# A change to a kernel

A Trainium2 kernel in raw Bass. Each change is traced through the code before it is run; then its result is given, and at the end why.

## The inputs

From the reference program:

~~~python
D_MODEL = 1024
BATCH = 1
SEQ = 1024
DEPTH = 1
GRID_W = 64
CTX_LEN = 256
MLA_HEADS = 8
QK_NOPE = 128
QK_ROPE = 64
V_DIM = 128
Q_LORA = 384
KV_LORA = 256
ROPE_BASE = 10000.0
ROPE_PAIRS = QK_ROPE // 4
Q_BLOCK = 128
ATTN_SCALE = (QK_NOPE + QK_ROPE) ** -0.5
MLA_WIDTH = MLA_HEADS * V_DIM
ML_HEADS = 4
ML_INNER = 1024
ML_HEAD_DIM = ML_INNER // ML_HEADS
QKV_BLOCK = 4
QKV_NBLK = ML_INNER // QKV_BLOCK
CONV_W = 5
CHUNK = 128
N_EXPERTS = 16
EXPERT_FF = 1024
CAP_FACTOR = 2
EPS = 1e-6
IN_SIZES = (Q_LORA, KV_LORA, QK_ROPE, ML_INNER, ML_INNER, D_MODEL, D_MODEL)
IN_DIM = Q_LORA + KV_LORA + QK_ROPE + 2 * ML_INNER + 2 * D_MODEL
DEPTH_2 = 2
D_MIX = D_MODEL
W_F = D_MIX // 4
W_ATT = D_MIX // 4
W_CONV = D_MIX // 4
W_POOL = D_MIX // 4
HEAD_DIM = 64
N_HEADS = W_ATT // HEAD_DIM
N_KV_HEADS = N_HEADS // 2
GQA = N_HEADS // N_KV_HEADS
KV_DIM = N_KV_HEADS * HEAD_DIM
ATT_SCALE = HEAD_DIM ** -0.5
ROPE_FREQS = HEAD_DIM // 4
ROPE_THETA = 10000.0
F_HEADS = 4
def setup_inputs(seed=0):
    out = dict(first_inputs(seed))
    for name, value in second_inputs(seed + 1).items():
        if name != "x":
            out[name + "_2"] = value
    return out
def setup_inputs(seed=0):
    import zlib
    import numpy as np
    out = dict(_drawn_inputs(seed))
    spreads = {}
    factors = {'ctx': 5.923,
     'c_ctx': 4.805,
     'b_mod': 3.984,
     'norm1': 8.0,
     'q_norm': 8.0,
     'w_uq': 4.228,
     'kv_norm': 8.0,
     'conv_b': 8.0,
     'ml_norm': 8.0,
     'ml_skip': 8.0,
     'norm2': 8.0,
     'final_norm': 2.93,
     'ctx_2': 8.0,
     'c_ctx_2': 6.458,
     'b_mod_2': 2.769,
     'q_gain_2': 23.506,
     'k_gain_2': 23.594,
     'conv_b_2': 42.648,
     'pool_scale_2': 10.571}
    for name, (base, spread) in spreads.items():
        noise = np.random.default_rng([zlib.crc32(name.encode()), seed]).standard_normal(out[name].shape)
        drawn = base * np.exp(spread * noise) if base else spread * noise
        out[name] = __import__('jax').numpy.asarray(drawn.astype(out[name].dtype))
    for name, factor in factors.items():
        out[name] = (out[name] * factor).astype(out[name].dtype)
    return out
~~~

## The kernel

This version passes the check below. Parts that the changes do not touch are left out, as marked.

~~~python
from contextlib import ExitStack
import numpy as np
import concourse.bass as bass
from concourse import mybir
F32 = mybir.dt.float32
FR = mybir.dt.float32r
I32 = mybir.dt.int32
U32 = mybir.dt.uint32
ALU = mybir.AluOpType
ACT = mybir.ActivationFunctionType
AX = mybir.AxisListType
ds = bass.ds
P = 128
BANK = 512
D = 1024
KD = D // P
N_LAT, N_CTX = 1024, 256
N_ALL = N_CTX + N_LAT
LT, CT = N_LAT // P, N_CTX // P
NT = LT + CT
# ... lines 21 to 23 left out
HEADS, NOPE, ROPE, VD = 8, 128, 64, 128
# ... lines 25 to 29 left out
ML_HEADS, DH = 4, 256
# ... lines 31 to 34 left out
PA_NORM1, PA_QN, PA_KVN, PA_CB, PA_MLN, PA_SKIP, PA_CW, PA_BM = 0, 8, 11, 13, 21, 29, 37, 77
PB_C, PB_NORM, PB_PS, PB_CB, PB_CW, PB_QG, PB_KG = 0, 32, 48, 52, 56, 68, 70
# ... lines 37 to 39 left out
T_Q, T_K, T_V, T_ZA, T_UF, T_ZF, T_B, T_C, T_H, T_ZC, T_UP, T_ZP = 0, 2, 3, 4, 6, 8, 10, 12, 14, 16, 18, 20
# ... lines 41 to 82 left out
class Phase(ExitStack):
    def __init__(self, nc, tag, to=None):
        super().__init__()
        self.nc, self.tag, self.sems, self.to = nc, tag, [], to
# ... lines 87 to 90 left out
    def sem(self, name):
        self.sems.append(self.nc.alloc_semaphore(f"{self.tag}_{name}"))
        return self.sems[-1]
# ... lines 94 to 103 left out
        self.eng, self.sem, self.n, self.base = eng, sem, 0, 0
# ... lines 105 to 109 left out
    last = len(pairs) - 1
# ... lines 111 to 124 left out
    cols = slice(c * BANK, (c + 1) * BANK)
# ... lines 126 to 134 left out
def modulation(nc, g):
    io = g.io
    NB = 4
    with Phase(nc, "mod") as ph:
# ... lines 139 to 162 left out
        w_in = [ph.sem(f"w_in{j}") for j in range(NB)]
# ... lines 164 to 169 left out
        with nc.Block(no_gpsimd_drain=True) as block:
# ... lines 171 to 210 left out
            def _(pe):
# ... lines 212 to 216 left out
                def columns(j):
                    pe.wait_ge(row_copied, j + 1)
                    for n in range(4):
                        at = 4 * j + n
# ... lines 221 to 540 left out
HALF_RING, HIGH_RING, QUARTERS = 4, 3, 3
# ... lines 542 to 546 left out
def first_order():
    order = [("q", m) for m in range(QL)] + [("kv", m) for m in range(KL)] + [("kr", 0)]
    gate = [(name, t) for t in range(KD) for name in ("z", "gml", "gmla")]
# ... lines 550 to 553 left out
FIRST = first_order()
AT = {tile: i for i, tile in enumerate(FIRST)}
FIRST_COL = {"q": 0, "kv": COL_KV, "xm": COL_XM, "z": COL_Z, "gml": COL_GML, "gmla": COL_GMLA}
MOD_BLOCKS = [(0, n, (0,)) for n in range(4, 12)] + [(1, n, (0, 1)) for n in range(6)] + \
# ... lines 558 to 586 left out
def mod_source(io, n):
    src, at, _ = MOD_BLOCKS[n]
# ... lines 589 to 593 left out
def project_first(nc, g):
# ... lines 595 to 597 left out
    with Phase(nc, "in", g.carry) as ph:
        raw, raw_in = g.raw, g.raw_in
        wh, wl = ph.sb("wh", [P, HIGH_RING, KH, P], FR), ph.sb("wl", [P, HIGH_RING, KH, P], FR)
        at = HALF_RING * (KD // 2) * P
# ... lines 602 to 604 left out
        ssq, sz, sg, so = (g.scratch[:, n * N_LAT:(n + 1) * N_LAT] for n in range(4))
# ... lines 606 to 609 left out
        mw = g.scratch[:, 14 * BANK:(14 + 2 * QUARTERS) * BANK].rearrange("p (q k n) -> p q k n", q=QUARTERS, k=2)
# ... lines 611 to 615 left out
        norm = TurnedRows(nc, g, ph, [(g.io["ctx"], CT // 2, 1, 0), (g.io["x"], LT // 2, 0, N_CTX)],
                          g.pa[:, PA_NORM1:PA_NORM1 + KD], g.mod1, 0, KD, g.scratch, g.tail[:], tp, ps[:, 1, 2, 0:P], loads=False)
# ... lines 618 to 624 stand in the diff
                 "s1_done", "s1_out", "so_ready", "bias_in", "bias_used", "quarter", "mod_ready",
                 "row_ready", "dve_step", "gates_full", "grow_ready", "gt_full", "mul_step")
        (high, low, used, ex_full, ex_dve, ex_act, cs_in, zeroed, sq_taken, sums_ready, root_ready, lat_done,
         kpe_ready, kpe_high, tap, conv_done, xc_done, gated, x_out, s1_done, s1_out, so_ready, bias_in, bias_used,
# ... lines 629 to 631 left out
        n_tiles = len(FIRST)
# ... lines 633 to 637 left out
        def pieces(i):
            ctx = [(slice(0, N_CTX), ps[:, i % 2, 2, 0:N_CTX])] if len(chunks_of(FIRST[i][0])) == 3 else []
# ... lines 640 to 642 left out
        def multiplied(eng, i):
            eng.wait_ge(used, 2 * i + 2)
        def evicted(eng, tile):
            eng.wait_ge(freed[AT[tile] % 2], AT[tile] // 2 + 1)
        with nc.Block(no_gpsimd_drain=True) as block:
            @block.sync
            def _(sp):
# ... lines 650 to 657 left out
                def quarter_in(u):
# ... lines 659 to 666 left out
                    sp.dma_start(mw[:, u % QUARTERS], src[:, 2 * q:2 * q + 2, :]).then_inc(w_got[u % QUARTERS], 16)
                sp.wait_ge(zeroed, 1)
                at = 0
# ... lines 670 to 813 left out
            def _(act):
# ... lines 815 to 830 left out
                def silu(t):
# ... lines 832 to 834 left out
                    else:
                        act.wait_ge(gated, t)
# ... lines 837 to 840 left out
                def evict(i):
# ... lines 842 to 851 left out
                    elif name == "xm":
                        if t == 0:
                            act.wait_ge(zeroed, 4)
                        else:
                            act.wait_ge(gated, t)
# ... lines 857 to 861 left out
                    else:
                        dst = {"z": sz, "gml": sg, "gmla": so}[name]
                        if t and name == "z":
# ... lines 865 to 870 stand in the diff
                def roots():
# ... lines 872 to 893 left out
                for i, (name, t) in enumerate(FIRST):
# ... lines 895 to 900 stand in the diff
                        roots()
# ... lines 902 to 906 left out
                    if i == GATES_OUT:
                        act.wait_ge(gated, KD)
# ... lines 909 to 916 left out
            def _(dve):
# ... lines 918 to 924 left out
                def mod_quarter(u):
# ... lines 926 to 932 left out
                    for k in range(2):
                        for s in conds:
                            a = accs[n % 3][:, s, :]
                            if len(conds) == 1 or s == 0:
                                mstep.eng.wait_ge(mul_step, mstep.n) if mstep.n else None
# ... lines 938 to 968 left out
                def key_rope():
                    dve.wait_ge(cs_in, 32)
                    t1 = sqt[:, 0:N_LAT]
# ... lines 972 to 1005 left out
                for i, (name, t) in enumerate(FIRST):
# ... lines 1007 to 1025 left out
                    if i == GATES_OUT + 2:
                        dve.wait_ge(gt_full, 1)
                        for c, (c0, cn) in enumerate(ALL_CHUNKS):
                            tiles = gacc[:, 0:4 * 96].rearrange("p (q n) -> p q n", n=96)[:, 0:cn // P, 32 * c:32 * c + 16]
                            dve.tensor_tensor(g.gts[:, c0 // P:(c0 + cn) // P, :], tiles,
                                              g.bg[:].rearrange("p (o n) -> p o n", o=1).to_broadcast([P, cn // P, 16]), ALU.add)
def wait_count(eng, sem, count):
    if not isinstance(count, int) or count > 0:
        eng.wait_ge(sem, count)
def head_weights(sp, g, head):
    q_cols = g.io["w_uq"].rearrange("(k p) n -> p k n", p=P)
    kv_cols = g.io["w_ukv"].rearrange("(k p) n -> p k n", p=P)
    mine = QK if head % 2 == 0 else NOPE
    sp.dma_start(g.wq[:, :, 0:mine], q_cols[:, :, ds(head * QK, mine)]).then_inc(g.wt_in, 16)
# ... lines 1040 to 1046 stand in the diff
        wq, wkv = g.wq, g.wkv
        qh, qlo = ph.sb("qh", [P, 2, N_LAT], FR), ph.sb("qlo", [P, 2, N_LAT], FR)
# ... lines 1049 to 1056 left out
        xc, s1 = ph.sb("xc", [P, 2, N_LAT]), ph.sb("s1", [P, 2, N_LAT])
        at = 4 * N_LAT + N_ALL
        cat = g.pre[:, at:at + 4 * HALF].rearrange("p (q d n) -> p q d n", q=2, d=2)
        rowb = g.pre[0:48, at + 4 * HALF:at + 4 * HALF + 2 * P].rearrange("p (s n) -> p s n", s=2)
# ... lines 1061 to 1070 left out
        ph.sems += [g.wt_in, g.so_out, *g.row_out]
# ... lines 1072 to 1077 left out
        inv_ready, p_ready = ph.sem("inv_ready"), ph.sem("p_ready")
        p_turned = ph.sem("p_turned")
# ... lines 1080 to 1086 stand in the diff
         back_in, row_ready, rows_out) = (ph.sem(n) for n in names)
        GATE_IN, INPUT_IN, BACK, TOPS, BEGIN, COLT = 1, 2, 3, (4, 5), 8, (10, 11, 12, 13)
        SPARE = slice(3 * P, 4 * P)
        forth, flipped = slice(0, HALF), slice(HALF, P)
        def serial(head, t):
            return head * LT + t if isinstance(head, int) and head < 2 and head * LT + t <= COLT[-1] else None
        def tile_rows(ap, d):
            return ap[..., d * HALF:d * HALF + NT * ML_HEADS]
        ROPE_USE, ROT_USE, TURN = 0, 4, 3
# ... lines 1096 to 1098 left out
        GROUPS = [(0, 4), (4, 4), (8, 2)]
        HALVES = [slice(c * BANK, (c + 1) * BANK) for c in range(2)]
# ... lines 1101 to 1117 left out
        def over_heads(eng, body):
            for j in range(2):
                body(j, j, j == 0)
            with eng.Fori(0, HEADS // 2 - 1) as i:
                for j in range(2):
                    body(2 * i + 2 + j, j, False)
        def stores_done(eng):
            eng.wait_ge(g.so_out, 16 * KD)
            for r in g.row_out:
                eng.wait_ge(r, 16 * len(MOD_BLOCKS))
        with nc.Block(no_gpsimd_drain=True) as block:
            @block.sync
            def _(sp):
                def load(head, j, first):
# ... lines 1132 to 1135 left out
                    if first:
                        sp.dma_start(cos[:], io["t_cos"]).then_inc(cs_in, 16)
                        sp.dma_start(sin[:], io["t_sin"]).then_inc(cs_in, 16)
                        stores_done(sp)
                        for s in range(2):
# ... lines 1141 to 1150 stand in the diff
                        for d in range(2):
                            sp.dma_start(g.rows_dram[q, d].rearrange("c h t -> (c h) t"),
                                         rowx[d * HALF + CT * ML_HEADS:d * HALF + NT * ML_HEADS, q, :]).then_inc(rows_out, 16)
                for head in range(HEADS):
# ... lines 1155 to 1158 left out
                sp.wait_ge(back_in, 32)
                sp.wait_ge(gg_done, 1)
# ... lines 1161 to 1192 stand in the diff
                gv = g.gts[:].rearrange("p u (d q h) -> p q d u h", d=2, q=2)
                for q in range(2):
                    pool.tensor_copy(cat[:, q, :, 0:NT * ML_HEADS].rearrange("p d (u h) -> p d u h", h=ML_HEADS),
# ... lines 1196 to 1203 stand in the diff
                    b, earlier = use(head, j, n)
# ... lines 1205 to 1268 left out
                def turn(head, j, t, c, more=None):
                    def make(b):
                        t0, tn = GROUPS[c]
# ... lines 1272 to 1316 left out
            def _(act):
# ... lines 1318 to 1350 left out
                def copy_turned(head, j, t, c):
                    t0, tn = GROUPS[c]
# ... lines 1353 to 1387 left out
            def _(dve):
# ... lines 1389 to 1491 left out
                def copy_last(head, j, t, first=False):
                    t0, tn = GROUPS[TURN - 1]
# ... lines 1494 to 1526 left out
G_G, G_EM, G_WK, G_KEEP = range(4)
# ... lines 1528 to 1534 left out
def mlstm(nc, g):
    io = g.io
    with Phase(nc, "mls", g.carry) as ph:
# ... lines 1538 to 1558 left out
        m_in = [ph.sem(f"m_in{j}") for j in range(2)]
# ... lines 1560 to 1603 left out
        with nc.Block(no_gpsimd_drain=True) as block:
            @block.sync
            def _(sp):
                for head in range(ML_HEADS):
# ... lines 1608 to 1611 left out
                    if head >= 2:
                        sp.wait_ge(x1_done, (head - 1) * NO)
                    for d in range(2):
                        sp.dma_start(mrow[:, j, d, :].rearrange("p (c t) -> p c t", t=P), spread(g.rows_dram[0, d, :, head])).then_inc(m_in[j], 16)
                    if head:
# ... lines 1617 to 1622 stand in the diff
                    out_weights(sp, g, k)
            @block.gpsimd
            def _(pool):
                def decay(gm):
                    head, m = divmod(gm, NO)
                    if head < ML_HEADS:
                        _, d, c = step_of(m)
                        if m == 0:
                            pool.wait_ge(m_in[head % 2], 32 * (head // 2 + 1))
                        if gm >= 4:
                            pool.wait_ge(e_done, gm - 3)
                        pool.tensor_tensor(x1[:, gm % 4, :], mrow[:, head % 2, d, c * P:(c + 1) * P], g.causal[:, d, :],
                                           ALU.add).then_inc(x1_done, 1)
                def add(head, m):
                    _, d, c = step_of(m)
                    pool.wait_ge(h_out, head * NO + m + 1)
                    dst = g.hs[:, c, head * DH:(head + 1) * DH]
                    pool.tensor_tensor(dst, dst, ho[:, m % 4, :], ALU.add).then_inc(added, 1)
# ... lines 1641 to 1643 left out
                for head in range(ML_HEADS):
                    pool.wait_ge(w_in, 32 * (head + 1))
# ... lines 1646 to 1649 left out
                    for m in range(NO):
# ... lines 1651 to 1658 left out
                        pool.tensor_tensor(pm[:, gm % 4, :], e[:, gm % 4, :], s[:, c, :], ALU.mult).then_inc(p_ready, 1)
# ... lines 1660 to 1664 left out
            def _(pe):
# ... lines 1666 to 1689 left out
                def output(head, m):
                    u, d, c = step_of(m)
                    gm = head * NO + m
                    pe.wait_ge(p_ready, gm + 1)
# ... lines 1694 to 1700 left out
                for head in range(ML_HEADS):
                    pe.wait_ge(g.m_in, 48 * (head + 1))
# ... lines 1703 to 1715 left out
            def _(act):
# ... lines 1717 to 1719 left out
                def weigh(head, n):
                    if n < NU:
# ... lines 1722 to 1725 left out
                        act.activation(vw[:, gn % 4, :], v[:, tile_of(u, d), :], ACT.Copy,
                                       scale=g.cols[:, head, tile_of(u, d), G_WK, d:d + 1]).then_inc(vw_ready, 1)
                def exp(head, m):
                    if m < NO:
                        u, d, _ = step_of(m)
                        gm = head * NO + m
                        act.wait_ge(x1_done, gm + 1)
                        if gm >= 4:
                            act.wait_ge(p_ready, gm - 3)
                        act.activation(e[:, gm % 4, :], x1[:, gm % 4, :], ACT.Exp, scale=-1.0,
                                       bias=g.cols[:, head, tile_of(u, d), G_G, d:d + 1]).then_inc(e_done, 1)
                def leave(head, m):
                    _, d, c = step_of(m)
# ... lines 1739 to 1745 stand in the diff
                        dst = ho[:, m % 4, :]
                        if ga >= 4:
                            act.wait_ge(added, ga - 3)
                    act.activation(dst, H[:, d, 0:DH], ACT.Copy, scale=dn[:, gm % 4, 2:3]).then_inc(h_out, 1)
# ... lines 1750 to 1788 left out
            def _(dve):
# ... lines 1790 to 1816 left out
                for head in range(ML_HEADS):
# ... lines 1818 to 1822 left out
                    for m in range(NO):
                        carry(head, m + CTX_U)
# ... lines 1825 to 1833 stand in the diff
    io = g.io
    with Phase(nc, "mrg", g.carry) as ph:
        w = g.w_out
        wr = ph.sb("wr", [P, KD, N_EXP])
        g1, a2, b2, n2 = (ph.sb(n, [P, D]) for n in ("g1", "a2", "b2", "n2"))
# ... lines 1839 to 1841 left out
        mt = ph.sb("mt", [P, 2, KD, P])
# ... lines 1843 to 1851 left out
        at = ph.ps("at", [P, BANK])
        x_in = [ph.sem(f"x_in{j}") for j in range(2)]
        stored = [ph.sem(f"stored{j}") for j in range(2)]
        g1_in, loaded, rms_var, rms_root, rms_inv = (ph.sem(n) for n in ("g1_in", "loaded", "rms_var", "rms_root", "rms_inv"))
        scaled, hs_turned, gated, summed, summed_halves = (ph.sem(n) for n in ("scaled", "hs_turned", "gated", "summed", "summed_halves"))
        multiplied, x1_done, squared, var_done, root_done = (ph.sem(n) for n in (
            "multiplied", "x1_done", "squared", "var_done", "root_done"))
# ... lines 1859 to 1862 left out
        halves = [slice(0, BANK), slice(BANK, D)]
        with nc.Block(no_gpsimd_drain=True) as block:
            @block.sync
            def _(sp):
                def rows_in(n):
                    if n >= 2:
                        sp.wait_ge(stored[n % 2], 32 * (n // 2))
# ... lines 1870 to 1903 stand in the diff
                for j in range(2):
                    pool.wait_ge(stored[j], 16 * LT)
            @block.tensor
            def _(pe):
                def turn_hs(n):
                    if n < LT:
                        if n >= 4:
                            pe.wait_ge(h2t_done, 2 * (n - 3))
                        for b in range(2):
                            pe.wait_ge(scaled, 2 * n + b + 1)
                            if n:
                                pe.wait_ge(gated, 2 * n)
                            for k in range(4):
                                mm = pe.transpose(tp[:, b, k * P:(k + 1) * P],
                                                  hs[:, n, (4 * b + k) * P:(4 * b + k + 1) * P], g.ident[:])
                            mm.then_inc(hs_turned, 1)
                def multiply(n):
                    if n >= 2:
                        pe.wait_ge(x1_done, n - 1)
                    j = n % 2
                    for k in range(KD):
# ... lines 1925 to 1928 left out
                        for c in range(2):
                            cols = slice(c * BANK, (c + 1) * BANK)
                            nc.tensor.matmul(acc[:, j, c, :], mh[:, j, k], wh[:, k, cols], start=k == 0, stop=False)
                            nc.tensor.matmul(acc[:, j, c, :], ml[:, j, k], wh[:, k, cols], start=False, stop=False)
# ... lines 1933 to 1938 stand in the diff
                            logits_of(n - 2)
# ... lines 1940 to 1943 left out
                def turn_rows(n):
                    pe.wait_ge(h2_done, n + 1)
                    pe.wait_ge(h2t_done, 2 * n)
                    pe.wait_ge(gated, 2 * min(n + 4, LT))
# ... lines 1948 to 1957 left out
                def turn_aff(n):
                    pe.wait_ge(aff, n + 1)
# ... lines 1960 to 1967 stand in the diff
                turn_aff(LT - 3)
# ... lines 1969 to 1973 left out
            def _(act):
# ... lines 1975 to 1979 left out
                def weight_high(k):
                    act.wait_ge(g.w_in[k % W_RING], 16 * (k // W_RING + 1))
                    act.activation(wh[:, k], w[:, k % W_RING], ACT.Copy).then_inc(w_high, 1)
                def scale(n, heads):
                    if n < LT:
                        for h in heads:
                            cols = slice(h * DH, (h + 1) * DH)
                            ins = act.activation(hs[:, n, cols], hs[:, n, cols], ACT.Copy, scale=ss[:, n, h:h + 1])
                        ins.then_inc(scaled, len(heads) // 2)
                def tile_high(n):
# ... lines 1990 to 2021 stand in the diff
                    for b in range(2):
# ... lines 2023 to 2026 left out
            def _(dve):
# ... lines 2028 to 2031 left out
                def gate(n):
                    if n < LT:
                        dve.wait_ge(g.ys_in[n % 2], 32 * (n // 2 + 1))
                        dve.wait_ge(hs_turned, 2 * n + 2)
                        if n >= 2:
                            dve.wait_ge(m_high, 2 * (n - 1))
                        dve.tensor_tensor(mt[:, n % 2], tp[:].rearrange("p b (k n) -> p (b k) n", k=4), g.sm1[:, n % 2],
                                          ALU.mult).then_inc(gated, 2)
                def tile_low(n):
                    if n < LT:
                        dve.wait_ge(m_high, 2 * n + 2)
                        dve.tensor_tensor(ml[:, n % 2], mt[:, n % 2], mh[:, n % 2].bitcast(F32), ALU.subtract).then_inc(m_low, 2)
# ... lines 2044 to 2048 left out
                dve.tensor_tensor(hv, hv, ss[:, 0, 0:2].rearrange("p (h o) -> p h o", o=1).to_broadcast([P, 2, DH]),
                                  ALU.mult).then_inc(scaled, 1)
                dve.wait_ge(g.ys_in[0], 32)
                for b in range(2):
                    four = slice(4 * b, 4 * b + 4)
                    dve.wait_ge(hs_turned, b + 1)
                    dve.tensor_tensor(mt[:, 0, four], tp[:, b].rearrange("p (k n) -> p k n", k=4), g.sm1[:, 0, four],
                                      ALU.mult).then_inc(gated, 1)
                    dve.wait_ge(gated, b + 1)
                    dve.tensor_tensor(mt[:, 0, four], mt[:, 0, four], g.ys[:, 0, four], ALU.add).then_inc(summed_halves, 1)
                weight_low(0)
                for b in range(2):
                    four = slice(4 * b, 4 * b + 4)
# ... lines 2062 to 2075 stand in the diff
                    if n:
                        copy_aff(n - 1)
# ... lines 2078 to 2083 left out
                def copy_aff(n):
# ... lines 2085 to 2088 left out
                    dve.tensor_copy(g.affT[h:h + N_EXP, col:col + P], at[h:h + N_EXP, 0:P]).then_inc(aff_c, 1)
                for n in range(LT):
# ... lines 2091 to 2093 left out
                        dve.wait_ge(stored[j], 32 * (n // 2))
                    step(dve.tensor_tensor(h2[:, j, :], acc[:, j].rearrange("p c n -> p (c n)"), g1[:], ALU.mult))
# ... lines 2096 to 2101 stand in the diff
                    step(dve.reciprocal(st[:, j, 3:4], st[:, j, 2:3]))
                    step(dve.scalar_tensor_tensor(h2[:, j, :], x[:, j, :], st[:, j, 3:4], a2[:], ALU.mult, ALU.mult))
# ... lines 2104 to 2127 left out
    src = g.io[name][e].rearrange("(u k p) n -> u p k n", p=P, k=2)
# ... lines 2129 to 2176 left out
def experts(nc, g):
    with Phase(nc, "exp", g.carry) as ph:
# ... lines 2179 to 2186 left out
        gate_ps, up_ps, tp, dn = (ph.ps(n, [P, 2, BANK]) for n in ("gate", "up", "tp", "dn"))
# ... lines 2188 to 2196 left out
        with nc.Block(no_gpsimd_drain=True) as block:
# ... lines 2198 to 2235 left out
            def _(pe):
                def unit(m, u, out, src_high, src_low):
                    pe.wait_ge(*low_of(m))
                    for k in range(2):
                        at = slice((2 * u + k) * P, (2 * u + k + 1) * P)
# ... lines 2241 to 2264 left out
                def gate(e, u):
                    if u == 0:
                        pe.wait_ge(x_low, e + 1)
                        if e:
                            pe.wait_ge(silu_done, e)
                    unit(gate_at(e) + u, u, gate_ps, xh[:, e % 2], xl[:, e % 2])
# ... lines 2271 to 2387 left out
Q_AT, K_AT, V_AT, UF_AT, ZF_AT, ZA_AT, N_PARTS = 0, 2, 3, 4, 6, 8, 10
HALF_RING = 4
# ... lines 2390 to 2397 left out
def project_in(nc, g, l, last, streams, flat):
# ... lines 2399 to 2405 left out
    with Phase(nc, f"pr{l}", g.carry) as ph:
# ... lines 2407 to 2453 left out
        with nc.Block(no_gpsimd_drain=True) as block:
# ... lines 2455 to 2486 left out
            def _(pe):
# ... lines 2488 to 2528 left out
                def turn(tile):
                    at = K_AT if tile == T_K else Q_AT + tile - T_Q
# ... lines 2531 to 2557 left out
            def _(act):
# ... lines 2559 to 2574 left out
                def evict(i):
# ... lines 2576 to 2581 left out
                    if tile in (T_Q, T_Q + 1):
                        t = tile - T_Q
                        out_of(i, g.parts[:, Q_AT + t, :], ACT.Copy, free=False,
                               scale=g.pb[:, PB_QG + l:PB_QG + l + 1])
# ... lines 2586 to 2795 left out
def attention_2(nc, g, l, last, prefetch):
    with Phase(nc, f"at{l}", g.carry) as ph:
# ... lines 2798 to 2810 left out
        scored, maxed, bias_ready, exped, inv_ready, q_rounded, q_done, y_gated = (ph.sem(n) for n in names)
# ... lines 2812 to 2834 left out
        def await_left(eng, f, n=0):
            if nth[f] > n:
                eng.wait_ge(free[bank_of[f]], nth[f] - n)
        with nc.Block(no_gpsimd_drain=True) as block:
# ... lines 2839 to 2902 left out
            def _(act):
# ... lines 2904 to 2914 left out
                def copy_four(u, what):
                    n, t0 = 2 * u + "eo".index(what[0]), 4 * int(what[1])
                    copy_turned((u, what), pT[:, n % 4, t0:t0 + 4, :].rearrange("p t d -> p (t d)"), tb[:, bank[what], :])
                def copy_tails(u):
                    n, t0 = 2 * u % 4, units[u][2] // P - 2
# ... lines 2920 to 2928 left out
                for c in range(3):
                    t0, tn = 4 * c, min(4, NT - 4 * c)
# ... lines 2931 to 3156 left out
def project_out(nc, g, l, jobs, normed=None):
    io = g.io
    with Phase(nc, f"po{l}", g.carry) as ph:
# ... lines 3160 to 3163 left out
        gate = ph.sb("gate", [P, 2, D])
# ... lines 3165 to 3169 left out
        loaded = ph.sem("loaded")
# ... lines 3171 to 3180 left out
        with nc.Block(no_gpsimd_drain=True) as block:
# ... lines 3182 to 3218 left out
            def _(act):
                def tile_high(n):
                    if n < len(tiles):
                        if n >= 2:
                            act.wait_ge(multiplied, n - 1)
                        col = tiles[n][3]
                        for h in range(2):
                            act.activation(oh[:, n % 2, 4 * h:4 * h + 4], g.o_halves[h][:, :, col:col + P], ACT.Copy).then_inc(o_high, 1)
# ... lines 3227 to 3255 left out
            def _(dve):
                def tile_low(n):
                    if n < len(tiles):
                        col = tiles[n][3]
                        for h in range(2):
                            at = slice(4 * h, 4 * h + 4)
# ... lines 3262 to 3317 left out
def layer(nc, g, l, sb):
    last = l == 1
    x, xc = (g.xb, None) if last else (g.xa, g.io["ctx_2"])
    streams = [("lat", N_CTX, N_LAT)] if last else [("ctx", 0, N_CTX), ("lat", N_CTX, N_LAT)]
    with ExitStack() as outer:
# ... lines 3323 to 3332 left out
        with ExitStack() as projecting:
            g.hT, g.hT_low = (sb(n, [P, KD, N_ALL], projecting, dt=FR, tag=f"l{l}") for n in ("h_high", "h_low"))
            with Phase(nc, f"pw{l}") as pw:
# ... lines 3336 to 3339 left out
                pw.sems += g.carry.sems
                g.carry.sems = []
# ... lines 3342 to 3344 left out
        with Phase(nc, f"wo{l}", None if last else g.carry) as wo:
# ... lines 3346 to 3359 left out
            if last:
                wo.sems += g.carry.sems
                g.carry.sems = []
class Shared:
    pass
def program(nc, io, out):
# ... lines 3366 to 3368 left out
    with ExitStack() as whole:
        def sb(name, shape, stack=whole, dt=F32, tag="g", side=None):
            return stack.enter_context(nc.sbuf_tensor(f"{tag}_{name}", shape, dt, side=side))
        def dram(name, shape, dt=F32):
            return nc.dram_tensor("g_" + name, shape, dt).ap()
        g.ident, g.rev, g.ones, g.block64, g.rot = (sb(n, [P, P]) for n in ("ident", "rev", "ones", "block64", "rot"))
        g.causal = sb("causal", [P, 2, P])
        g.pa = sb("pa", [P, P])
# ... lines 3377 to 3381 left out
        g.bg = sb("bg", [P, 16])
# ... lines 3383 to 3390 stand in the diff
        g.rows_dram = dram("rows_dram", [2, 2, LT, ML_HEADS, P])
        g.bd_dram = dram("bd_dram", [KD, P, 3, P])
        g.x1 = dram("x1", [N_LAT, D])
        g.h2 = dram("h2", [N_LAT, D])
        g.xa = dram("xa", [N_LAT, D])
        g.xb = dram("xb", [N_LAT, D])
        g.xn = dram("xn", [N_ALL, D])
# ... lines 3398 to 3400 left out
        with ExitStack() as moe:
            with ExitStack() as first:
                g.gts = sb("gts", [P, NT, 16], first)
                ahead = ExitStack()
                g.pre = sb("pre", [P, PRE], ahead)
# ... lines 3406 to 3412 stand in the diff
                    g.kpe_hi = sb("kpe_hi", [P, N_ALL], att, FR)
# ... lines 3414 to 3418 left out
                    g.wt_in, g.so_out = nc.alloc_semaphore("wt_in"), nc.alloc_semaphore("so_out")
                    g.row_out = [nc.alloc_semaphore(f"row_out{j}") for j in range(2)]
                    with scr, Phase(nc, "iw") as iw:
# ... lines 3422 to 3425 left out
                        iw.sems += g.carry.sems
                        g.carry.sems = []
# ... lines 3428 to 3431 left out
                    g.cols = sb("cols", [P, ML_HEADS, NT, 4, 2], read, side="right")
                    g.ss = sb("ss", [P, LT, ML_HEADS], read, side="right")
                    g.y_stored = nc.alloc_semaphore("y_stored")
                    with ExitStack() as heads:
                        g.yT = sb("yT", [P, HEADS, N_LAT], heads, side="right")
                        attention(nc, g)
                with Phase(nc, "mli") as mli:
                    mli.sems.append(g.m_in)
                    g.hs = sb("hs", [P, LT, D], read, side="right")
                    g.ys, g.sm1 = (sb(n, [P, 2, KD, P], read, side="right") for n in ("ys", "sm1"))
                    g.w_out = sb("w_out", [P, W_RING, D], read, side="right")
                    g.w_in = [nc.alloc_semaphore(f"w_in{s}") for s in range(W_RING)]
                    g.ys_in = [nc.alloc_semaphore(f"ys_in{j}") for j in range(2)]
                    mlstm(nc, g)
                    mli.sems += g.carry.sems
# ... lines 3447 to 3453 stand in the diff
                read.close()
            g.scattered = nc.alloc_semaphore("scattered")
# ... lines 3456 to 3494 left out
~~~

## The check

Each version is built for the chip and then run in the instruction-level simulator with its race detector on. The run must end, and the outputs must be finite and agree with the reference within bounds. A version can fail by a data race, a semaphore race, a deadlock, NaN or inf, wrong values, a read of memory that it has not written, or a refusal by the build. The simulator fills memory that was never written with NaN and refuses most reads of bytes that still belong to an earlier tile.

## Change 1, to the kernel above

~~~diff
--- before.py
+++ after.py
@@ -618,7 +618,7 @@
         early = {NT - 2: [(0, 0, 0)], NT - 1: [(0, 1, 0), (1, 0, 0)]}
         freed = [ph.sem(f"freed{j}") for j in range(2)]
         w_got = [ph.sem(f"w_got{j}") for j in range(QUARTERS)]
-        key_split = ph.sem("key_split")
+        key_split, s1_normed = ph.sem("key_split"), ph.sem("s1_normed")
         so_out, row_out = g.so_out, g.row_out
         names = ("high", "low", "used", "ex_full", "ex_dve", "ex_act", "cs_in", "zeroed", "sq_taken", "sums_ready",
                  "root_ready", "lat_done", "kpe_ready", "kpe_high", "tap", "conv_done", "xc_done", "gated", "x_out",
@@ -865,6 +865,7 @@
                             act.wait_ge(s1_out, 16 * t)
                         if t and name == "gml":
                             act.wait_ge(s1_done, t)
+                            act.wait_ge(g.s1m_out, 16 * t)
                         if t and name == "gmla":
                             act.wait_ge(so_out, 16 * t)
                         act.activation(dst[:], lat_of(i), ACT.Sigmoid).then_inc(freed[i % 2], 1)
@@ -895,6 +896,13 @@
                     high_part(2 * i + HIGH_RING)
                     evict(i)
                     high_part(2 * i + HIGH_RING + 1)
+                    if i >= 1 and FIRST[i - 1][0] == "gml":
+                        t = FIRST[i - 1][1]
+                        act.wait_ge(s1_done, t + 1)
+                        act.activation(sg[:], sz[:], ACT.Copy, scale=g.pa[:, PA_MLN + t:PA_MLN + t + 1]).then_inc(s1_normed, 1)
+                        act.wait_ge(s1_normed, t + 1)
+                        act.dma_start(g.s1m_dram[:, :, t, :].rearrange("n p c -> p n c"), sg[:].rearrange("p (n c) -> p n c", c=P)
+                                      ).then_inc(g.s1m_out, 16)
                     if i >= 1 and FIRST[i - 1][0] == "xm":
                         silu(FIRST[i - 1][1])
                     if i == AT["z", 0] + 1:
@@ -1040,7 +1048,7 @@
     if head % 2 == 0:
         sp.dma_start(g.wq[:, :, QK:], q_cols[:, :, ds((head + 1) * QK + NOPE, ROPE)]).then_inc(g.wt_in, 16)
     sp.dma_start(g.wkv, kv_cols[:, :, ds(head * (NOPE + VD), NOPE + VD)]).then_inc(g.wt_in, 16)
-LAST_PIECES = 4
+LAST_PIECES = [(0, 4), (4, 6), (6, 7), (7, 8)]
 def attention(nc, g):
     io = g.io
     with Phase(nc, "att", g.carry) as ph:
@@ -1080,7 +1088,6 @@
         cs_in, y_out, y_gated = ph.sem("cs_in"), ph.sem("y_out"), ph.sem("y_gated")
         x_skip, x_gated, y_mul = ph.sem("x_skip"), ph.sem("x_gated"), ph.sem("y_mul")
         sm_in = [ph.sem(f"sm_in{j}") for j in range(2)]
-        s1_normed, s1m_out = ph.sem("s1_normed"), [ph.sem(f"s1m_out{j}") for j in range(2)]
         names = ("cleared", "cat_done", "to_act", "act_step", "dve_step", "ends_done", "start_done", "pre_done", "wi_done",
                  "cols_ready", "gg_done", "wi_pre", "back_in", "row_ready", "rows_out")
         (cleared, cat_done, to_act, act_step, dve_step, ends_done, start_done, pre_done, wi_done, cols_ready, gg_done, wi_pre,
@@ -1141,10 +1148,13 @@
                             sp.dma_start(rowb[:, s, :], rows(g.modrow[s])[48:96]).then_inc(back_in, 16)
                     if head >= 2:
                         sp.wait_ge(y_gated, head - 1)
-                        sp.wait_ge(s1m_out[j], 16 * (head // 2))
+                        store_head(head - 2)
                     sp.dma_start(sm[:, j:j + 1, :], g.sm_dram[ds(head, 1)].rearrange("o p n -> p o n")).then_inc(sm_in[j], 16)
                     sp.dma_start(xc[:, j:j + 1, :], g.xc_dram[ds(head, 1), :, N_CTX:].rearrange("o p n -> p o n")).then_inc(sm_in[j], 16)
                     sp.dma_start(s1[:, j:j + 1, :], g.s1_dram[ds(head, 1)].rearrange("o p n -> p o n")).then_inc(sm_in[j], 16)
+                def store_head(head, t0=0, t1=LT):
+                    sp.dma_start(g.y_dram[t0:t1, :, head, :].rearrange("n p t -> p n t"),
+                                 g.yT[:, head, t0 * P:t1 * P].rearrange("p (n t) -> p n t", t=P)).then_inc(g.y_stored, 16)
                 def gate_rows_out():
                     for q, sem in ((0, row_ready), (1, wi_done)):
                         sp.wait_ge(sem, 1)
@@ -1161,32 +1171,37 @@
                 sp.wait_ge(qp_ready, HEADS)
                 sp.wait_ge(y_out, (HEADS - 1) * LT)
                 head_inputs(sp, g, 0)
+                sp.wait_ge(y_gated, HEADS - 1)
+                store_head(HEADS - 2)
+                for n, (t0, t1) in enumerate(LAST_PIECES):
+                    sp.wait_ge(y_gated, HEADS + n)
+                    store_head(HEADS - 1, t0, t1)
             @block.gpsimd
             def _(pool):
                 def gate(head, j, first):
+                    at = TIMES[head]
+                    pool.wait_ge(p_ready, at[0] + 1)
                     pool.wait_ge(sm_in[j], (head - j) * 24 + 48)
                     x = xc[:, j:j + 1, :]
                     pool.tensor_tensor(x, x, g.pa[:, PA_SKIP + head:PA_SKIP + head + 1].rearrange("p (o n) -> p o n", o=1).to_broadcast(
                         [P, 1, N_LAT]), ALU.mult).then_inc(x_skip, 1)
                     pool.wait_ge(x_skip, head + 1)
+                    pool.wait_ge(p_ready, at[1] + 1)
                     pool.tensor_tensor(x, x, s1[:, j:j + 1, :], ALU.mult).then_inc(x_gated, 1)
                     pool.wait_ge(x_gated, head + 1)
-                    s = s1[:, j:j + 1, :]
-                    pool.tensor_tensor(s, s, g.pa[:, PA_MLN + head:PA_MLN + head + 1].rearrange("p (o n) -> p o n", o=1).to_broadcast(
-                        [P, 1, N_LAT]), ALU.mult).then_inc(s1_normed, 1)
-                    pool.wait_ge(s1_normed, head + 1)
-                    pool.dma_start(g.s1m_dram[head], s1[:, j, :]).then_inc(s1m_out[j], 16)
                     for n, (t0, t1) in enumerate(PIECES if head == HEADS - 1 else [(0, LT)]):
                         cols = slice(t0 * P, t1 * P)
+                        if n == 0 and head < HEADS - 1:
+                            pool.wait_ge(p_ready, at[2] + 1)
                         pool.wait_ge(y_out, LT * head + t1)
                         y = g.yT[:, ds(head, 1), cols]
                         pool.tensor_tensor(y, y, sm[:, j:j + 1, cols], ALU.mult).then_inc(y_mul, 1)
                         pool.wait_ge(y_mul, head + n + 1)
+                        if head < HEADS - 1:
+                            pool.wait_ge(p_ready, at[3] + 1)
                         pool.tensor_tensor(y, y, x[:, :, cols], ALU.add).then_inc(y_gated, 1)
-                        pool.wait_ge(y_gated, head + n + 1)
-                        pool.dma_start(g.y_dram[head, :, cols], g.yT[:, head, cols]).then_inc(g.y_stored, 16)
-                PIECES = [(0, 4), (4, 6), (6, 7), (7, 8)]
-                assert len(PIECES) == LAST_PIECES
+                PIECES = LAST_PIECES
+                TIMES = [(5, 8, 11, 12), (13, 15, 17, 18)] + [tuple(LT * head + t for t in (3, 4, 9, 10)) for head in range(2, HEADS)]
                 pool.memset(cat[:], 0.0).then_inc(cleared, 1)
                 pool.memset(start[:], 0.0).then_inc(cleared, 1)
                 pool.wait_ge(cleared, 2)
@@ -1196,8 +1211,6 @@
                                      gv[:, q]).then_inc(cat_done, 1)
                 for head in range(HEADS):
                     gate(head, head % 2, head == 0)
-                for j in range(2):
-                    pool.wait_ge(s1m_out[j], 16 * (HEADS // 2))
             @block.tensor
             def _(pe):
                 def into_bank(head, j, n, make):
@@ -1617,6 +1630,8 @@
                         sp.wait_ge(qw_done, 4 * head)
                     for d in range(2):
                         sp.dma_start(wrow[:, d, :].rearrange("p (c t) -> p c t", t=P), spread(g.rows_dram[1, d, :, head])).then_inc(w_in, 16)
+                sp.wait_ge(g.y_stored, 16 * (HEADS - 1 + len(LAST_PIECES)))
+                sp.wait_ge(g.s1m_out, 16 * KD)
                 for n in range(2):
                     tile_operands(sp, g, n)
                 for k in range(W_RING):
@@ -1739,7 +1754,7 @@
                     gm, ga = head * NO + m, head * (NO // 2) + m - NO // 2
                     act.wait_ge(inv_done, gm + 1)
                     if gm == 0:
-                        act.wait_ge(g.y_stored, 16 * (HEADS - 1 + LAST_PIECES))
+                        act.wait_ge(g.y_stored, 16 * (HEADS - 1 + len(LAST_PIECES)))
                     if m < NO // 2:
                         dst = g.hs[:, c, head * DH:(head + 1) * DH]
                     else:
@@ -1825,9 +1840,8 @@
                         denominator(head, m)
 W_RING = 4
 def tile_operands(sp, g, n):
-    cols = slice(n * P, (n + 1) * P)
     for dst, src in ((g.ys, g.y_dram), (g.sm1, g.s1m_dram)):
-        sp.dma_start(dst[:, n % 2], src[:, :, cols].rearrange("k p n -> p k n")).then_inc(g.ys_in[n % 2], 16)
+        sp.dma_start(dst[:, n % 2], src[n]).then_inc(g.ys_in[n % 2], 16)
 def out_weights(sp, g, k):
     sp.dma_start(g.w_out[:, k % W_RING], g.io["w_out"][k * P:(k + 1) * P, :]).then_inc(g.w_in[k % W_RING], 16)
 def merge(nc, g):
@@ -1870,34 +1884,34 @@
                     sp.dma_start(x[:, n % 2, :], io["x"][n * P:(n + 1) * P, :]).then_inc(x_in[n % 2], 16)
                 rows_in(0)
                 sp.dma_start(g1[:], spread(g.modrow[0, 2 * D:3 * D])).then_inc(g1_in, 16)
+                sp.wait_ge(summed_halves, 2)
+                tile_operands(sp, g, 2)
                 for k in range(W_RING, KD):
                     sp.wait_ge(w_low, k - W_RING + 1)
                     out_weights(sp, g, k)
+                    if k == 6:
+                        sp.wait_ge(summed_halves, 3)
+                        tile_operands(sp, g, 3)
                 sp.dma_start(a2[:], spread(g.modrow[0, 4 * D:5 * D])).then_inc(loaded, 16)
                 sp.dma_start(n2[:], spread(io["norm2"])).then_inc(loaded, 16)
                 sp.dma_start(b2[:], spread(g.modrow[0, 3 * D:4 * D])).then_inc(loaded, 16)
                 sp.dma_start(wr[:], io["w_router"].rearrange("(k p) n -> p k n", p=P)).then_inc(loaded, 16)
                 rows_in(1)
                 for n in range(2, LT):
-                    if n == 2:
-                        sp.wait_ge(summed_halves, 2)
-                    else:
-                        sp.wait_ge(summed, n - 2)
-                    tile_operands(sp, g, n)
-                    if n >= 3:
-                        rows_in(n - 1)
-                rows_in(LT - 1)
+                    rows_in(n)
+                    if n + 2 < LT:
+                        sp.wait_ge(summed, n - 1)
+                        tile_operands(sp, g, n + 2)
             @block.gpsimd
             def _(pool):
                 def add(n):
                     if n < LT:
+                        pool.wait_ge(x1_done, n - 1)
                         pool.wait_ge(gated, 2 * n + 2)
                         pool.tensor_tensor(mt[:, n % 2], mt[:, n % 2], g.ys[:, n % 2], ALU.add).then_inc(summed, 1)
                 pool.memset(g.affT[:], 0.0).then_inc(aff_clear, 1)
-                for n in range(1, 3):
-                    add(n)
                 for n in range(LT):
-                    add(n + 3)
+                    add(n + 2)
                     pool.wait_ge(h2_done, n + 1)
                     pool.dma_start(g.x1[n * P:(n + 1) * P, :], x[:, n % 2, :]).then_inc(stored[n % 2], 16)
                     pool.dma_start(g.h2[n * P:(n + 1) * P, :], h2[:, n % 2, :]).then_inc(stored[n % 2], 16)
@@ -1933,6 +1947,8 @@
                             mm = nc.tensor.matmul(acc[:, j, c, :], mh[:, j, k], wl[:, k, cols], start=False, stop=k == KD - 1)
                         if k == KD - 1:
                             mm.then_inc(multiplied, 1)
+                        if (n, k) == (0, 1):
+                            turn_hs(1)
                         if k == (6 if n == 0 else 0):
                             turn_hs(n + 2)
                         if k == 2 and n >= 2:
@@ -1960,8 +1976,7 @@
                     pe.wait_ge(aff_c, n)
                     h = 32 * (n // HALF_T)
                     nc.tensor.matmul(at[h:h + N_EXP, 0:P], pr[:, n % 2, :], g.ident[:], start=True, stop=True).then_inc(aff_t, 1)
-                for n in range(2):
-                    turn_hs(n)
+                turn_hs(0)
                 for n in range(LT):
                     multiply(n)
                 logits_of(LT - 2)
@@ -1990,32 +2005,34 @@
                     if n < LT:
                         if n >= 2:
                             act.wait_ge(multiplied, n - 1)
-                        act.wait_ge(summed, n)
+                            act.wait_ge(summed, n - 1)
                         act.activation(mh[:, n % 2], mt[:, n % 2], ACT.Copy).then_inc(m_high, 2)
                 act.wait_ge(rms_var, 1)
                 act.activation(ss[:], ss[:], ACT.Sqrt).then_inc(rms_root, 1)
                 act.wait_ge(rms_inv, 1)
                 act.wait_ge(scaled, 1)
                 scale(0, [2, 3])
-                scale(1, range(ML_HEADS))
                 weight_high(0)
                 for b in range(2):
                     act.wait_ge(summed_halves, b + 1)
                     act.activation(mh[:, 0, 4 * b:4 * b + 4], mt[:, 0, 4 * b:4 * b + 4], ACT.Copy).then_inc(m_high, 1)
                 for k in range(1, KD):
                     weight_high(k)
-                    if k == 4:
+                    if k == 1:
+                        scale(1, range(ML_HEADS))
+                    if k == 3:
+                        act.wait_ge(summed_halves, 3)
                         tile_high(1)
                     if k == 5:
                         scale(2, range(ML_HEADS))
                 scale(3, range(ML_HEADS))
                 for n in range(LT):
                     j = n % 2
-                    tile_high(n + 2)
                     act.wait_ge(x1_done, n + 1)
                     act.activation(junk[:], x[:, j, :], ACT.Square, accum_out=st[:, j, 0:1]).then_inc(squared, 1)
                     act.wait_ge(var_done, n + 1)
                     act.activation(st[:, j, 2:3], st[:, j, 1:2], ACT.Sqrt).then_inc(root_done, 1)
+                    tile_high(n + 2)
                     scale(n + 4, range(ML_HEADS))
                     if n:
                         probabilities(n - 1)
@@ -2062,14 +2079,16 @@
                     dve.wait_ge(m_high, b + 1)
                     ins = dve.tensor_tensor(ml[:, 0, four], mt[:, 0, four], mh[:, 0, four].bitcast(F32), ALU.subtract)
                     ins.then_inc(m_low, 1)
-                gate(1)
                 for k in range(1, KD):
                     weight_low(k)
-                    if k == 5:
+                    if k == 1:
+                        gate(1)
+                    if k == 2:
+                        dve.wait_ge(gated, 4)
+                        dve.tensor_tensor(mt[:, 1], mt[:, 1], g.ys[:, 1], ALU.add).then_inc(summed_halves, 1)
+                    if k == 4:
                         tile_low(1)
                 gate(2)
-                dve.wait_ge(loaded, 16 * 4)
-                step(dve.scalar_tensor_tensor(a2[:], a2[:], 1.0, n2[:], ALU.add, ALU.mult))
                 dve.wait_ge(g1_in, 16)
                 def softmax(n):
                     j = n % 2
@@ -2096,6 +2115,9 @@
                     dve.wait_ge(x_in[j], 16 * (n // 2 + 1))
                     dve.tensor_tensor(x[:, j, :], x[:, j, :], h2[:, j, :], ALU.add).then_inc(x1_done, 1)
                     gate(n + 3)
+                    if n == 0:
+                        dve.wait_ge(loaded, 16 * 4)
+                        step(dve.scalar_tensor_tensor(a2[:], a2[:], 1.0, n2[:], ALU.add, ALU.mult))
                     dve.wait_ge(squared, n + 1)
                     dve.tensor_scalar(st[:, j, 1:2], st[:, j, 0:1], 1.0 / D, EPS, ALU.mult, ALU.add).then_inc(var_done, 1)
                     dve.wait_ge(root_done, n + 1)
@@ -3383,8 +3405,8 @@
         g.mod2 = sb("mod2", [P, 2, 48])
         g.modrow = dram("modrow", [2, 96 * P])
         g.s1_dram = dram("s1_dram", [KD, P, N_LAT])
-        g.s1m_dram = dram("s1m_dram", [KD, P, N_LAT])
-        g.y_dram = dram("y_dram", [KD, P, N_LAT])
+        g.s1m_dram = dram("s1m_dram", [LT, P, KD, P])
+        g.y_dram = dram("y_dram", [LT, P, HEADS, P])
         g.sm_dram = dram("sm_dram", [KD, P, N_LAT])
         g.xm_dram = dram("xm_dram", [KD, P, W_PAD])
         g.xc_dram = dram("xc_dram", [KD, P, N_ALL])
@@ -3406,7 +3428,7 @@
                 g.m_xc = g.pre[:, 0:2 * N_ALL].rearrange("p (t n) -> p t n", t=2)
                 g.m_xm = g.pre[:, 2 * N_ALL:2 * (N_ALL + W_PAD)].rearrange("p (t n) -> p t n", t=2)
                 g.m_bd = g.pre[:, 2 * (N_ALL + W_PAD):PRE].rearrange("p (t q n) -> p t q n", t=2, q=3)
-                g.m_in = nc.alloc_semaphore("m_in")
+                g.m_in, g.s1m_out = nc.alloc_semaphore("m_in"), nc.alloc_semaphore("s1m_out")
                 with ExitStack() as att:
                     g.ql = sb("ql", [P, QL, N_LAT], att)
                     g.kl = sb("kl", [P, KL, N_ALL], att)
@@ -3447,7 +3469,7 @@
                     g.carry.sems = []
                 ahead.close()
                 with Phase(nc, "mw") as mw:
-                    mw.sems += [g.y_stored, *g.w_in, *g.ys_in]
+                    mw.sems += [g.y_stored, g.s1m_out, *g.w_in, *g.ys_in]
                     merge(nc, g)
                     mw.sems += g.carry.sems
                     g.carry.sems = []
~~~

### Trace

1. Hunks in order.
- `project_first`: new `s1_normed`. The `gml` eviction waits `g.s1m_out`. ACT writes `sg` from `sz` and stores it to `s1m_dram`.
- Attention: `LAST_PIECES` becomes a list. The local `s1m_out` pair goes. The SP queue stores `yT` by `store_head`. Pool gains `p_ready` waits and loses the norm multiply, its stores and its final waits.
- `mlstm`: SP waits `y_stored` and `s1m_out`. ACT's count uses `len`.
- Merge: `tile_operands` takes whole blocks. Loads, `add`, `turn_hs(1)`, `scale(1)`, `tile_high`, `gate(1)` and the `a2` step move. Tile 1 is summed on DVE.
- Allocation: both DRAM layouts change; `g.s1m_out` is allocated and listed in `mw.sems`.

2. Do the new DRAM layouts match? `s1m_dram` is [8,128,8,128]. `g.s1m_dram[:, :, t, :]` turned to `p n c` is [128,8,128], and `sg` split by `c=P` is the same. `y_dram[t0:t1,:,head,:]` gives [128,n,128] against the `yT` slice. The reader takes `src[n]`, [128,8,128], the shape of `dst[:, n % 2]`. All element order is partition, block, column.

3. Is the ACT scaling ordered inside the first phase? At i = AT[gml,t]+1 it waits `s1_done` ≥ t+1, so Pool has finished s1. The gate list puts `gmla` after `gml` and before the next `z`, whose eviction comes later on ACT. The self wait `s1_normed` ≥ t+1 precedes the DMA. For t=1 the eviction waits 16, for t=7 it waits 112, each the full count of the earlier stores. One DMA is in flight at a time, so these waits are unambiguous. The scale is a [P,1] fp32 operand, which ACT takes. DVE's loop lines are left out.

4. Who observes the eighth store? It reads `sg`, the part 2048..3071 of `g.scratch`. No eviction follows it. The printed waits on `g.s1m_out` are the eviction's, at most 112, and `sp.wait_ge(g.s1m_out, 16 * KD)` in `mlstm`. Between them lies the whole attention phase. The scratch is released by `with scr, Phase(nc, "iw") as iw`, before `attention(nc, g)` allocates `qh`, `qlo`, `xc` and `s1`.

5. Does anything else order that read with the new owners of the bytes? `stores_done` is what attention uses: it waits `g.so_out` at 16*KD and each `g.row_out`, but not `g.s1m_out`. The `so` slice sits right after `sg` in the same scratch, and its store is likewise left unfinished at the phase's end. The old code had no such store from `sg`. The Trainium skill's DMA page says completion is not FIFO on an issuing engine, so later ACT or SP stores prove nothing about this one. Ending a block drains engines; the DMA page makes the full semaphore count the sign that data moved. Which attention tensor covers `sg`'s bytes is left out, so overlap is likely rather than proven. This stays open as a data race.

6. Attention stores. Heads 0 to 5 go out in loads 2 to 7 after `y_gated` ≥ head-1. Then `y_gated` ≥ 7 releases head 6, and 8, 9, 10, 11 release the four pieces. Pool gives 7 + 4 = 11 increments. `y_stored` reaches 16*11, the count both waits ask. ACT waits it before the first `hs` write and SP before `ys`.

7. Can the `p_ready` waits lock? Head 0 needs 6, 9, 12, 13, the last three from head 1. Head 1 needs up to 19, in head 2 tile 2. Head 6 has 48+10+1 = 59. Head 7 uses only 60 and 61, under 64. `load(3)` waits `y_gated` ≥ 2, hence `p_ready` 19, and head 2's own inputs come from `load(2)`, which needs only head 0 gated. Taking eight `p_ready` increments a head, as `serial` counts tiles, no cycle shows; the hidden SP lines cannot be traced. Slot reuse of `xc` and `s1` remains covered by `y_gated` ≥ head-1.

8. Merge start. PE turns tile 0 and multiplies k=0,1, then `turn_hs(1)` needs `scaled` 4. ACT gives it after `weight_high(1)`. DVE's `gate(1)` after `weight_low(1)` waits `hs_turned` 4, so nothing circles. DVE then waits `gated` 4 and raises `summed_halves` to 3 at k=2. ACT's `tile_high(1)` at k=3 follows, and DVE's `tile_low(1)` at k=4 gets `m_high` 4. `tp` is rewritten only after `gated` ≥ 2.

9. Merge operands. Tile 2 replaces slot 0 after `summed_halves` 2, tile 3 slot 1 after 3. In the SP loop n=2 waits `summed` 1, which now means tile 2, and loads tile 4; n=5 waits 4, tile 5, and loads tile 7. Pool's n=0 adds tile 2 after `x1_done` 1 and `gated` 6; n=5 adds tile 7 after `x1_done` 6. ACT's tile 2 waits `summed` 1. Counts agree.

10. Merge cycles. DVE n=0 runs `gate(3)` with `m_high` 4 already given. DVE n=1 runs `gate(4)`, needing `m_high` 6 from ACT after `root_done` of n=0, and tile 4, whose `rows_in(2)` needs the stores released by `h2_done` 1. Both predate it. The `tile_low(n + 2)` call is in left-out lines; the printed stretch from `x1_done` to `var_done` holds none. The `a2` step waits 64 on `loaded` and precedes its first use in `h2`.

11. Weighing: layouts, counts and the merge pipeline close. The exposed access is the last read of `sg` by the ACT DMA, finished only for `mlstm`, while attention takes over the scratch with `stores_done` unaware of it. If those bytes are reused, as the stack order suggests, the detector meets an unordered read and write there. A data race is the forecast, with doubt from the unseen placement.

Verdict before the run: it fails with a data race (chance of passing: 42 in 100).

### Result

The version failed with a data race.

~~~text
RaceCondition: Single-core race (core 0)
WRITE(g_yT) without proper synchronization with prior op READ(g_scratch) that updates s1m_out to 128, but this WRITE only waited on s1m_out >= 112 since its last clear or decrement (64 increments before that are not counted). The prior op is SDMA packets on HWDGE queue of Activation (qActDynamicHW) engines 0,1,2,3,4,5,6,7,8,9,10,11,12,13,14,15 (#65 on engine 0).
Prior Instruction I-4022 : ACT DMACopy wait:S[in_s1_normed]>=8 out=[dt.float32@g_s1m_dram_set+896:[[1024, 128], [131072, 8], [1, 128]]] in=[dt.float32@g_scratch_set+2048:[[10240, 128], [128, 8], [1, 128]]] queue=qActDynamicHW mode=Copy oob_is_err=True cce_op=AluOpType.bypass single_packet=False ant_dge_precooked=True  update:S[s1m_out]+=16
Current Instruction I-7643 : DVE TensorCopy wait:S[att_full0]>=24 out=[dt.float32@g_yT_set+896:[[8192, 128], [1, 128]]] in=[dt.float32@att_tb_set+256:[[1024, 128], [1, 128]]]  update:S[att_y_out]++1
~~~

## Trying a fix

Steps 4 and 5 found it. ACT's I-4022, the eighth store, reads `g_scratch` from 2048 and raises `s1m_out` to 128; DVE's I-7643 writes `g_yT` after only 112. DVE must observe 128 first; waiting in `copy_last` orders its later output copies directly.

~~~diff
--- before.py
+++ after.py
@@ -1504,4 +1504,6 @@
                         dve.tensor_scalar(e[:], rowx[:, 0, :], -1.0, ms[:], ALU.mult, ALU.add).then_inc(wi_pre, 1)
                 def copy_last(head, j, t, first=False):
+                    if isinstance(head, int) and head == 0:
+                        dve.wait_ge(g.s1m_out, 16 * KD)
                     t0, tn = GROUPS[TURN - 1]
                     b, earlier = turn_use(head, j, t, TURN - 1)
~~~

All eight stores are issued before attention, so the wait for 128 can be met, and `s1m_out` is not cleared until `mw`. The output copy of a tile likely follows `copy_last` of that tile on DVE, so the write to `yT` comes after the last read of `sg`. Repeated waits in head 0 change no count. The remaining risk is a later fault in the moved attention or merge steps that this race hid. Chance of passing: 77 in 100.

The patched version passed the check.

The run confirms that the wait orders the reported write; it was not run on a chip. This cures the fault and keeps the whole change. No run shows which of the repeated head 0 waits is needed. The order rests on a guess at left-out lines, that `copy_last` comes before the output copies, which the cause's "orders its later output copies directly" states flatly. Whether a wait added to `stores_done` would also order DVE's write rests on left-out lines, since its only printed caller is SP.

## Why change 1 failed

The rule comes from the message: a write into bytes that a DMA reads must be ordered behind that DMA. Before the change no printed DMA read `sg`, so `stores_done` had no count to take for it.

Chip harm is unclear. The DMA page ties landed data to the full count, but within one ring a later completion also proves earlier reads finished. Which engine issues the `so` stores is not printed.

The trace in hindsight. Steps 4 and 5 decided it. The result settles step 5's open doubt: at least some of the bytes go to `g.yT`, which step 4's list of "`qh`, `qlo`, `xc` and `s1`" did not include.

Step 5 is false in one clause, as far as ACT goes: "so later ACT or SP stores prove nothing about this one". Within one queue of an SDMA engine a later completion guarantees that earlier descriptors have finished reading, and this store runs on all 16 engines. A later 16-engine ACT store would therefore prove its read done; an SP store, on another queue, would not.

Step 5's overlap was a guess from the stack order. Step 7 rested partly on left-out SP lines. The patched version passed, so no second fault showed.

To carry over. When a change adds DMA stores out of memory that is reused later, check that the new owner's first write is ordered behind the last store's read. Its full count gives that order, and so does a later completion on every ring that the store uses; the count of the earlier stores does not.
